# Forgetting-attention logits: causal mask and cumulative gate folded into PSUM, with reworked identity/mask constants and one fewer scratch slot

A Trainium2 kernel in Tile, reviewed for correctness before it was run.

## The reference

~~~python
import jax, jax.numpy as jnp
from jax import lax
import numpy as np
D_MODEL = 1024
BATCH = 1
SEQ = 512
DEPTH = 1
N_BRANCH = 4
BRANCH_WIDTH = 512
EPS = 1e-6
Q_BLOCK = 128
GM_GROUPS = 4
GM_CHUNK = 128
GM_GROUP_DIM = BRANCH_WIDTH // GM_GROUPS
DSA_HEADS = 4
DSA_HEAD_DIM = BRANCH_WIDTH // DSA_HEADS
DSA_LATENT = 128
IDX_HEADS = 4
IDX_DIM = 64
TOPK_MAX = 256
CONV_WIDTH = 3
FOX_HEADS = 4
FOX_HEAD_DIM = BRANCH_WIDTH // FOX_HEADS
W = BRANCH_WIDTH
IN_SPLITS = (
    W, W, W,
    W, DSA_LATENT, IDX_HEADS * IDX_DIM, IDX_DIM, IDX_HEADS, W,
    W, W, W, W,
    W, W, W, FOX_HEADS, W,
    N_BRANCH * D_MODEL,
)
IN_WIDTH = sum(IN_SPLITS)
kernel_name = "hybrid_parallel_gated_mixers"
def rms_norm(x, g):
    xf = x.astype(jnp.float32)
    y = xf * lax.rsqrt(jnp.mean(xf * xf, axis=-1, keepdims=True) + EPS)
    return (y * g.astype(jnp.float32)).astype(x.dtype)
def layer_norm(x, g, b):
    xf = x.astype(jnp.float32)
    mu = jnp.mean(xf, axis=-1, keepdims=True)
    var = jnp.mean(jnp.square(xf - mu), axis=-1, keepdims=True)
    y = (xf - mu) * lax.rsqrt(var + EPS)
    return (y * g.astype(jnp.float32) + b.astype(jnp.float32)).astype(x.dtype)
def to_blocks(a):
    b, s = a.shape[0], a.shape[1]
    return jnp.moveaxis(a.reshape(b, s // Q_BLOCK, Q_BLOCK, *a.shape[2:]), 1, 0)
def from_blocks(a):
    nb, b = a.shape[0], a.shape[1]
    return jnp.moveaxis(a, 0, 1).reshape(b, nb * Q_BLOCK, a.shape[-1])
def chunked_spatial_gating(u, v, ln_g, ln_b, w_s, b_s):
    bsz, s, _ = v.shape
    v = layer_norm(v, ln_g, ln_b)
    vc = v.reshape(bsz, s // GM_CHUNK, GM_CHUNK, GM_GROUPS, GM_GROUP_DIM)
    mask = jnp.tril(jnp.ones((GM_CHUNK, GM_CHUNK), dtype=bool))
    w = jnp.where(mask[None], w_s, jnp.zeros_like(w_s))
    mixed = jnp.einsum('gts,bcsge->bctge', w, vc) + jnp.transpose(b_s)[None, None, :, :, None]
    return u * mixed.reshape(bsz, s, W)
def dsa_attention(q, c_kv, q_idx, k_idx, w_idx, kv_g, w_uk, w_uv):
    bsz, s, _ = q.shape
    k_sel = min(TOPK_MAX, s // 4)
    c = rms_norm(c_kv, kv_g)
    qh = q.reshape(bsz, s, DSA_HEADS, DSA_HEAD_DIM)
    q_lat = jnp.einsum('bshd,hld->bshl', qh, w_uk)
    qi = q_idx.reshape(bsz, s, IDX_HEADS, IDX_DIM)
    wi = w_idx * (IDX_HEADS ** -0.5)
    key_pos = jnp.arange(s)
    gather = jax.vmap(lambda cb, ib: cb[ib])
    def block(args):
        qlb, qib, wib, blk = args
        pos_q = blk * Q_BLOCK + jnp.arange(Q_BLOCK)
        dots = jnp.einsum('bqhd,bsd->bqhs', qib, k_idx).astype(jnp.float32) * (IDX_DIM ** -0.5)
        score = jnp.einsum('bqh,bqhs->bqs', wib.astype(jnp.float32), jax.nn.relu(dots))
        causal = key_pos[None, :] <= pos_q[:, None]
        score = jnp.where(causal[None], score, -jnp.inf)
        _, idx = lax.top_k(score, k_sel)
        valid = idx <= pos_q[None, :, None]
        c_sel = gather(c, idx)
        logits = jnp.einsum('bqhl,bqkl->bqhk', qlb, c_sel).astype(jnp.float32) * (DSA_HEAD_DIM ** -0.5)
        logits = jnp.where(valid[:, :, None, :], logits, -jnp.inf)
        p = jax.nn.softmax(logits, axis=-1).astype(c.dtype)
        o_lat = jnp.einsum('bqhk,bqkl->bqhl', p, c_sel)
        o = jnp.einsum('bqhl,hld->bqhd', o_lat, w_uv)
        return o.reshape(bsz, Q_BLOCK, W)
    nb = s // Q_BLOCK
    out = lax.map(block, (to_blocks(q_lat), to_blocks(qi), to_blocks(wi), jnp.arange(nb)))
    return from_blocks(out)
def short_gated_conv(b_gate, c_gate, x_in, conv_w):
    s = x_in.shape[1]
    y = c_gate * x_in
    yp = jnp.pad(y, ((0, 0), (CONV_WIDTH - 1, 0), (0, 0)))
    conv = conv_w[0] * yp[:, 0:s]
    for j in range(1, CONV_WIDTH):
        conv = conv + conv_w[j] * yp[:, j:j + s]
    return b_gate * conv
def forgetting_attention(q, k, v, f_logit, b_f):
    bsz, s, _ = q.shape
    qh = q.reshape(bsz, s, FOX_HEADS, FOX_HEAD_DIM)
    kh = k.reshape(bsz, s, FOX_HEADS, FOX_HEAD_DIM)
    vh = v.reshape(bsz, s, FOX_HEADS, FOX_HEAD_DIM)
    cum = jnp.cumsum(jax.nn.log_sigmoid((f_logit + b_f).astype(jnp.float32)), axis=1)
    cum_k = jnp.transpose(cum, (0, 2, 1))
    key_pos = jnp.arange(s)
    def block(args):
        qb, cq, blk = args
        pos_q = blk * Q_BLOCK + jnp.arange(Q_BLOCK)
        logits = jnp.einsum('bqhd,bshd->bhqs', qb, kh).astype(jnp.float32) * (FOX_HEAD_DIM ** -0.5)
        logits = logits + jnp.transpose(cq, (0, 2, 1))[..., None] - cum_k[:, :, None, :]
        logits = jnp.where((key_pos[None, :] <= pos_q[:, None])[None, None], logits, -jnp.inf)
        p = jax.nn.softmax(logits, axis=-1).astype(vh.dtype)
        o = jnp.einsum('bhqs,bshd->bqhd', p, vh)
        return o.reshape(bsz, Q_BLOCK, W)
    nb = s // Q_BLOCK
    out = lax.map(block, (to_blocks(qh), to_blocks(cum), jnp.arange(nb)))
    return from_blocks(out)
def hybrid_layer(x, norm_g, w_in, gm_ln_g, gm_ln_b, gm_w_s, gm_b_s, dsa_kv_g, dsa_w_uk, dsa_w_uv,
                 conv_w, fox_b_f, w_branch, w_out):
    bsz, s, d = x.shape
    h = rms_norm(x, norm_g)
    proj = h @ w_in
    points = [int(p) for p in np.cumsum(np.array(IN_SPLITS))[:-1]]
    (a_u, a_v, a_z,
     b_q, b_c, b_qi, b_ki, b_wi, b_z,
     c_b, c_c, c_x, c_z,
     d_q, d_k, d_v, d_f, d_z,
     gates) = jnp.split(proj, points, axis=-1)
    y_a = chunked_spatial_gating(a_u, a_v, gm_ln_g, gm_ln_b, gm_w_s, gm_b_s) * jax.nn.silu(a_z)
    y_b = dsa_attention(b_q, b_c, b_qi, b_ki, b_wi, dsa_kv_g, dsa_w_uk, dsa_w_uv) * jax.nn.silu(b_z)
    y_c = short_gated_conv(c_b, c_c, c_x, conv_w) * jax.nn.silu(c_z)
    y_d = forgetting_attention(d_q, d_k, d_v, d_f, fox_b_f) * jax.nn.silu(d_z)
    ys = jnp.stack([y_a, y_b, y_c, y_d], axis=0)
    branch_d = jnp.einsum('nbsw,nwd->bsnd', ys, w_branch)
    g = jax.nn.sigmoid(gates.reshape(bsz, s, N_BRANCH, d))
    merged = jnp.sum(g * branch_d, axis=2)
    return x + merged @ w_out
def setup_inputs(seed: int = 0) -> dict:
    key = jax.random.key(seed)
    ks = jax.random.split(key, 16)
    f32 = jnp.float32
    nrm = lambda k, shp, sc: jax.random.normal(k, shp, f32) * sc
    return {
        'x': nrm(ks[0], (BATCH, SEQ, D_MODEL), 1.0),
        'norm_g': 1.0 + nrm(ks[1], (DEPTH, D_MODEL), 0.05),
        'w_in': nrm(ks[2], (DEPTH, D_MODEL, IN_WIDTH), D_MODEL ** -0.5),
        'gm_ln_g': 1.0 + nrm(ks[3], (DEPTH, W), 0.05),
        'gm_ln_b': nrm(ks[4], (DEPTH, W), 0.02),
        'gm_w_s': nrm(ks[5], (DEPTH, GM_GROUPS, GM_CHUNK, GM_CHUNK), GM_CHUNK ** -0.5),
        'gm_b_s': 1.0 + nrm(ks[6], (DEPTH, GM_GROUPS, GM_CHUNK), 0.1),
        'dsa_kv_g': 1.0 + nrm(ks[7], (DEPTH, DSA_LATENT), 0.05),
        'dsa_w_uk': nrm(ks[8], (DEPTH, DSA_HEADS, DSA_LATENT, DSA_HEAD_DIM), DSA_LATENT ** -0.5),
        'dsa_w_uv': nrm(ks[9], (DEPTH, DSA_HEADS, DSA_LATENT, DSA_HEAD_DIM), DSA_LATENT ** -0.5),
        'conv_w': nrm(ks[10], (DEPTH, CONV_WIDTH, W), CONV_WIDTH ** -0.5),
        'fox_b_f': jax.random.uniform(ks[11], (DEPTH, FOX_HEADS), f32, minval=1.0, maxval=4.0),
        'w_branch': nrm(ks[12], (DEPTH, N_BRANCH, W, D_MODEL), W ** -0.5),
        'w_out': nrm(ks[13], (DEPTH, D_MODEL, D_MODEL), 0.5 * D_MODEL ** -0.5),
        'final_g': 1.0 + nrm(ks[14], (D_MODEL,), 0.05),
    }
def reference(x, norm_g, w_in, gm_ln_g, gm_ln_b, gm_w_s, gm_b_s, dsa_kv_g, dsa_w_uk, dsa_w_uv,
              conv_w, fox_b_f, w_branch, w_out, final_g):
    h = x
    for l in range(DEPTH):
        h = hybrid_layer(h, norm_g[l], w_in[l], gm_ln_g[l], gm_ln_b[l], gm_w_s[l], gm_b_s[l],
                         dsa_kv_g[l], dsa_w_uk[l], dsa_w_uv[l], conv_w[l], fox_b_f[l],
                         w_branch[l], w_out[l])
    return rms_norm(h, final_g)
_drawn_inputs = setup_inputs
def setup_inputs(seed=0):
    import zlib
    import numpy as np
    out = dict(_drawn_inputs(seed))
    spreads = {}
    factors = {'gm_ln_g': 8.0, 'gm_ln_b': 51.332, 'gm_b_s': 3.536, 'dsa_kv_g': 8.0, 'fox_b_f': 29.088}
    for name, (base, spread) in spreads.items():
        noise = np.random.default_rng([zlib.crc32(name.encode()), seed]).standard_normal(out[name].shape)
        drawn = base * np.exp(spread * noise) if base else spread * noise
        out[name] = __import__('jax').numpy.asarray(drawn.astype(out[name].dtype))
    for name, factor in factors.items():
        out[name] = (out[name] * factor).astype(out[name].dtype)
    return out
~~~

## The kernel before

This version passed the check below.

~~~python
from contextlib import ExitStack, contextmanager
import concourse.bass as bass
import concourse.tile as tile
from concourse import mybir
from concourse.masks import make_identity
from concourse._compat import with_exitstack
F32 = mybir.dt.float32
F32R = mybir.dt.float32r
AF = mybir.ActivationFunctionType
ALU = mybir.AluOpType
AX = mybir.AxisListType
EPS = 1e-6
BIG = 1e30
TAKEN = -3e38
P = 128
S = 512
D = 1024
W = 512
NT = S // P
NK = D // P
NH = 4
TOPK = 128
A_U, A_V, A_Z = 0, 512, 1024
B_Q, B_C, B_QI, B_KI, B_WI, B_Z = 1536, 2048, 2176, 2432, 2496, 2500
C_B, C_C, C_X, C_Z = 3012, 3524, 4036, 4548
D_Q, D_K, D_V, D_F, D_Z = 5060, 5572, 6084, 6596, 6600
GATES = 7112
@with_exitstack
def hybrid_kernel(ctx: ExitStack, tc, x, norm_g, w_in, gm_ln_g, gm_ln_b, gm_w_s, gm_b_s,
                  dsa_kv_g, dsa_w_uk, dsa_w_uv, conv_w, fox_b_f, w_branch, w_out, final_g, out):
    nc = tc.nc
    x, w_in, out = x[0], w_in[0], out[0]
    PSUM = bass.MemoryType.PSUM
    act = ctx.enter_context(tc.tile_pool(name="act", bufs=1))
    hh = act.tile([P, NK, S], F32R, name="hh")
    hl = act.tile([P, NK, S], F32R, name="hl")
    const = ctx.enter_context(tc.tile_pool(name="const", bufs=1))
    wpool = ctx.enter_context(tc.tile_pool(name="wpool", bufs=1))
    sb = ctx.enter_context(tc.tile_pool(name="sb", bufs=1))
    mm = ctx.enter_context(tc.tile_pool(name="mm", bufs=4, space=PSUM))
    at = ctx.enter_context(tc.tile_pool(name="at", bufs=4, space=PSUM))
    def big(name, dtype=F32R, shape=(P, 4, 512)):
        return sb.tile(list(shape), dtype, tag="big", name=name, bufs=8)
    def qk_tile(name, dtype=F32R, shape=(P, 4, 512)):
        return sb.tile(list(shape), dtype, tag="qk", name=name, bufs=2)
    def pt_tile(name, dtype=F32R, shape=(P, 4, 512)):
        return sb.tile(list(shape), dtype, tag="pt", name=name, bufs=2)
    def pair(name):
        return big(name + "h"), big(name + "l")
    def tmp(name, dtype=F32, cols=S):
        return sb.tile([P, cols], dtype, tag="tmp", name=name, bufs=9)
    def small(name, cols=1, bufs=4):
        return sb.tile([P, cols], F32, tag=name, name=name, bufs=bufs)
    def psum(name):
        return at.tile([P, S], F32, tag="at", name=name)
    def bcast_rows(src, n):
        return bass.AP(tensor=src.tensor, offset=src.offset, ap=[[0, P], [1, n]])
    weights_by = {"eng": nc.vector}
    def split(hi, lo, src, scale=None, eng=nc.vector):
        if scale is None:
            nc.scalar.activation(hi, src, AF.Copy)
            eng.tensor_tensor(lo, src, hi.bitcast(F32), op=ALU.subtract)
        else:
            nc.scalar.activation(hi, src, AF.Copy, scale=scale)
            nc.vector.scalar_tensor_tensor(lo, src, scale, hi.bitcast(F32),
                                           op0=ALU.mult, op1=ALU.subtract)
    def mm3(ps, lh, ll, rh, rl, start, stop):
        nc.tensor.matmul(ps, lh, rh, start=start, stop=False)
        nc.tensor.matmul(ps, lh, rl, start=False, stop=False)
        nc.tensor.matmul(ps, ll, rh, start=False, stop=stop)
    def rsqrt(dst, src, scale, n=1):
        v = small("rs_v", n) if n == 1 else small("rs_w", n, 1)
        nc.vector.tensor_scalar(v, src, scale, EPS, op0=ALU.mult, op1=ALU.add)
        nc.gpsimd.tensor_tensor(dst, v, negh[:, 0:n], op=ALU.pow)
    def raw_tile(shape, name):
        return wpool.tile(shape, F32, tag="raw", name=name, bufs=2)
    def load_w(col):
        raw = raw_tile([P, NK, 256], "raw")
        nc.sync.dma_start(raw, w_in[:, col:col + 256].rearrange("(k p) c -> p k c", p=P))
        return raw
    def wtiles(shape):
        return tuple(wpool.tile(shape, F32R, tag="w" + s, name="w" + s, bufs=4) for s in "hl")
    def unit(raw, s):
        wh, wl = wtiles([P, NK, P])
        split(wh, wl, raw[:, :, s * P:(s + 1) * P], eng=weights_by["eng"])
        return wh, wl
    def proj_fm(wu, m=P):
        wh, wl = wu
        ps = mm.tile([P, S], F32, tag="mm", name="ps_fm")
        for k in range(NK):
            nc.tensor.matmul(ps[:m], wh[:, k, :], hh[:, k, :], start=(k == 0), stop=False)
            nc.tensor.matmul(ps[:m], wh[:, k, :], hl[:, k, :], start=False, stop=False)
            if k == 4:
                point()
        for k in range(NK):
            nc.tensor.matmul(ps[:m], wl[:, k, :], hh[:, k, :], start=False, stop=(k == NK - 1))
        return ps
    def load_tm(w, half, cols):
        raw = raw_tile([P, 4, 512], "rawt")
        nc.sync.dma_start(raw, w[half * 512:(half + 1) * 512, cols].rearrange("(k p) c -> p k c", p=P))
        return raw
    def units_tm(w, cols):
        us = []
        for half in range(2):
            raw = load_tm(w, half, cols)
            for j in range(2):
                wh, wl = wtiles([P, 2, 512])
                split(wh, wl, raw[:, 2 * j:2 * j + 2, :])
                us.append((wh, wl))
        return us
    def term_tm(ps, ah, al, wh, wl, k):
        nc.tensor.matmul(ps, ah, wh, start=(k == 0), stop=False)
        nc.tensor.matmul(ps, ah, wl, start=False, stop=False)
        nc.tensor.matmul(ps, al, wh, start=False, stop=(k == NK - 1))
    order = mybir.DependencyInfo(mybir.DependencyClass.NoSync, mybir.DependencyReason.DATA)
    @contextmanager
    def in_order():
        code = nc.cur_bb.bb.instructions
        start, last = len(code), {}
        yield
        for i in code[start:]:
            if i.engine in (mybir.EngineType.PE, mybir.EngineType.DVE, mybir.EngineType.Activation):
                if i.engine in last:
                    tc.add_manual_dep(i, last[i.engine].name, order, reason="in_order")
                last[i.engine] = i
    topk_steps, attn_steps = [], []
    rate = {"topk": 0, "attn": 0}
    def step(q, n):
        while n > 0 and q:
            try:
                next(q[0])
                n -= 1
            except StopIteration:
                q.pop(0)
    def point():
        step(topk_steps, rate["topk"])
        step(attn_steps, rate["attn"])
    xts = [pt_tile("xt", F32, (P, 2, D)) for _ in range(2)]
    xs2 = [qk_tile("xs", F32, (P, 2, D)) for _ in range(2)]
    gB = big("gB", F32, (P, D))
    dvr = [raw_tile([P, 4, 512], "rawt") for _ in range(2)]
    dvw = [pair("dvw") for _ in range(2)]
    def load_x(t):
        nc.sync.dma_start(xts[t // 2][:, t % 2, :], x[t * P:(t + 1) * P, :])
    def load_dv(i):
        nc.sync.dma_start(dvr[i // 2][:, (i % 2) * 2:(i % 2) * 2 + 2, :],
                          w_in[i * 256:(i + 1) * 256, D_V:D_V + W].rearrange("(k p) c -> p k c", p=P))
    g1 = big("g1", F32, (1, D))
    load_x(0)
    nc.sync.dma_start(g1, norm_g)
    load_dv(0)
    load_x(1)
    load_dv(1)
    load_dv(2)
    load_dv(3)
    load_x(2)
    load_x(3)
    ident = const.tile([P, P], F32, name="ident")
    make_identity(nc, ident)
    negh = const.tile([P, 8], F32, name="negh")
    nc.vector.memset(negh, -0.5)
    causal = const.tile([P, P], F32, name="causal")
    nc.gpsimd.memset(causal, 0.0)
    nc.gpsimd.affine_select(out=causal, in_=causal, compare_op=ALU.is_ge, fill=-BIG, base=0,
                            pattern=[[-1, P]], channel_multiplier=1)
    up = const.tile([P, S], F32R, name="up")
    upf = tmp("upf")
    nc.gpsimd.memset(upf, 1.0)
    nc.gpsimd.affine_select(out=upf, in_=upf, compare_op=ALU.is_ge, fill=0.0, base=0,
                            pattern=[[1, S]], channel_multiplier=-1)
    nc.vector.tensor_copy(up, upf)
    def norm_x(t):
        xt = xts[t // 2][:, t % 2, :]
        xs = xs2[t // 2][:, t % 2, :]
        ss = small("ss")
        nc.scalar.activation(xs, xt, AF.Square, accum_out=ss)
        rs = small("rs")
        rsqrt(rs, ss, 1.0 / D)
        for half in range(2):
            hs = slice(half * 512, half * 512 + 512)
            nc.vector.scalar_tensor_tensor(xs[:, hs], xt[:, hs], rs, gB[:, hs],
                                           op0=ALU.mult, op1=ALU.mult)
        return xs
    def transposed_x(t, xs):
        for half in range(2):
            pt = at.tile([P, 4, P], F32, tag="at", name="pt")
            for j in range(4):
                k = half * 4 + j
                nc.tensor.transpose(pt[:, j, :], xs[:, k * P:(k + 1) * P], ident)
            split(hh[:, half * 4:half * 4 + 4, t * P:(t + 1) * P],
                  hl[:, half * 4:half * 4 + 4, t * P:(t + 1) * P], pt)
    def dv_split(i):
        js = slice((i % 2) * 2, (i % 2) * 2 + 2)
        wh, wl = dvw[i // 2]
        split(wh[:, js, :], wl[:, js, :], dvr[i // 2][:, js, :])
    ps_dv = [mm.tile([P, W], F32, tag="mm", name="ps_dv") for _ in range(NT)]
    def dv_product(t, i):
        ts_ = slice(t * P, (t + 1) * P)
        for k in (2 * i, 2 * i + 1):
            wh, wl = dvw[k // 4]
            term_tm(ps_dv[t], hh[:, k, ts_], hl[:, k, ts_], wh[:, k % 4, :], wl[:, k % 4, :], k)
    with in_order():
        warm = psum("warm")
        for _ in range(8):
            nc.tensor.transpose(warm[:, 0:P], ident, ident)
        for half in range(2):
            gs = slice(half * 512, half * 512 + 512)
            gp = psum("gp")
            nc.tensor.matmul(gp, up[0:1, 0:P].bitcast(F32), g1[:, gs], start=True, stop=True)
            nc.vector.tensor_copy(gB[:, gs], gp)
        xs = norm_x(0)
        dv_split(0)
        transposed_x(0, xs)
        xs = norm_x(1)
        dv_product(0, 0)
        dv_split(1)
        transposed_x(1, xs)
        dv_product(0, 1)
        dv_product(1, 0)
        dv_product(1, 1)
        dv_split(2)
        xs = norm_x(2)
        dv_split(3)
        dv_product(0, 2)
        dv_product(1, 2)
        transposed_x(2, xs)
        xs = norm_x(3)
        dv_product(0, 3)
        dv_product(1, 3)
        dv_product(2, 0)
        dv_product(2, 1)
        transposed_x(3, xs)
        dv_product(2, 2)
        dv_product(2, 3)
        for i in range(4):
            dv_product(3, i)
    vfh, vfl = pair("vf")
    for t in range(NT):
        split(vfh[:, t, :], vfl[:, t, :], ps_dv[t])
    rows = tmp("rows", cols=P)[0:13, :]
    nc.sync.dma_start(rows[0:12, :], conv_w[0].rearrange("j (t p) -> (j t) p", p=P))
    nc.sync.dma_start(rows[12:13, :], dsa_kv_g)
    bfB = const.tile([P, NH], F32, name="bfB")
    nc.sync.dma_start(bfB, bcast_rows(fox_b_f, NH))
    gmp = big("gmp", F32)
    lgB, lbB, bsB, gw = (gmp[:, i, :] for i in range(4))
    nc.sync.dma_start(lgB, bcast_rows(gm_ln_g, W))
    nc.sync.dma_start(lbB, bcast_rows(gm_ln_b, W))
    nc.sync.dma_start(bsB, bcast_rows(gm_b_s, W))
    nc.sync.dma_start(gw.rearrange("t (g s) -> t g s", s=P), gm_w_s[0].rearrange("g t s -> t g s"))
    rawc = raw_tile([P, NK, P], "rawc")
    nc.sync.dma_start(rawc, w_in[:, B_C:B_C + P].rearrange("(k p) c -> p k c", p=P))
    rawi = raw_tile([P, NK, 72], "rawi")
    for c0, n, src in ((0, 68, B_KI), (68, 4, D_F)):
        nc.sync.dma_start(rawi[:, :, c0:c0 + n],
                          w_in[:, src:src + n].rearrange("(k p) c -> p k c", p=P))
    ps_c = proj_fm(unit(rawc, 0))
    wh, wl = wtiles([P, NK, 72])
    split(wh, wl, rawi)
    ps_i = proj_fm((wh, wl), 72)
    kq = [big("kq", shape=(P, 4, S)) for _ in range(2)]
    wf = tmp("wf")
    nc.vector.tensor_copy(wf[64:72, :], ps_i[64:72, :])
    kf = tmp("kf")
    nc.vector.tensor_copy(kf[0:64], ps_i[0:64])
    nc.sync.dma_start(kf[64:128], kf[0:64])
    kih, khl = kq[0][:, 0, :], kq[0][:, 1, :]
    nc.scalar.activation(kih, kf, AF.Copy)
    nc.scalar.activation(khl[0:64], kf[0:64], AF.Copy)
    nc.vector.tensor_tensor(khl[64:128], kf[64:128], kih[64:128].bitcast(F32), op=ALU.subtract)
    rawq = load_w(B_QI)
    qis = []
    for u in range(2):
        ps = proj_fm(unit(rawq, u))
        qf, qs = tmp("qf"), tmp("qs")
        nc.scalar.activation(qf, ps, AF.Copy)
        nc.sync.dma_start(qs[0:64], qf[64:128])
        nc.sync.dma_start(qs[64:128], qf[0:64])
        even, odd, low = (kq[(2 + 3 * u + i) // 4][:, (2 + 3 * u + i) % 4, :] for i in range(3))
        for dst, own, other in ((even, slice(0, 64), slice(64, 128)), (odd, slice(64, 128), slice(0, 64))):
            nc.scalar.activation(dst[own], qf[own], AF.Copy)
            nc.scalar.activation(dst[other], qs[other], AF.Copy)
            nc.vector.tensor_tensor(low[own], qf[own], dst[own].bitcast(F32), op=ALU.subtract)
        qis += [(even, low), (odd, low)]
        if u == 0:
            sp = psum("sp")
            rp = psum("rp")
            nc.tensor.transpose(rp[:, 0:13], rows, ident[0:13, 0:13])
            for t in range(NT):
                nc.tensor.transpose(sp[:, 8 * t:8 * t + 8], wf[64:72, t * P:(t + 1) * P],
                                    ident[64:72, 64:72])
            prm = const.tile([P, 45], F32, name="prm")
            nc.vector.tensor_copy(prm[:, 0:32], sp[:, 0:32])
            nc.vector.tensor_copy(prm[:, 32:45], rp[:, 0:13])
            wif = prm[:, 0:32].rearrange("p (t c) -> p t c", c=8)
            kvg = prm[:, 44:45]
            sq = tmp("sq")
            nc.scalar.activation(sq, ps_c, AF.Square)
            sqh, sql = (tmp("sq" + s, F32R) for s in "hl")
            split(sqh, sql, sq)
            ms = psum("ms")
            for t in range(NT):
                ts_ = slice(t * P, (t + 1) * P)
                nc.tensor.matmul(ms[:, 2 * t:2 * t + 2], sqh[:, ts_], up[:, P:P + 2],
                                 start=True, stop=False)
                nc.tensor.matmul(ms[:, 2 * t:2 * t + 2], sql[:, ts_], up[:, P:P + 2],
                                 start=False, stop=True)
            rc = small("rc", 2 * NT, 1)
            rsqrt(rc, ms[:, 0:2 * NT], 1.0 / P, 2 * NT)
        else:
            dg = sb.tile([P, NT, P], F32, tag="tmp", name="dg", bufs=9)
            nc.vector.tensor_tensor(dg, ident[:, None, :].to_broadcast([P, NT, P]),
                                    rc[:, 0::2, None].to_broadcast([P, NT, P]), op=ALU.mult)
            dgh, dgl = (tmp("dg" + s, F32R) for s in "hl")
            split(dgh, dgl, dg.rearrange("p t c -> p (t c)"))
            rb_ = psum("rb")
            nc.tensor.matmul(rb_, up[:, P:2 * P], dgh, start=True, stop=False)
            nc.tensor.matmul(rb_, up[:, P:2 * P], dgl, start=False, stop=True)
            cn = tmp("cn")
            nc.scalar.activation(cn, ps_c, AF.Copy)
            nc.vector.tensor_tensor(cn, rb_, cn, op=ALU.mult)
            cth = const.tile([P, S], F32R, name="cth")
            ctl = const.tile([P, S], F32R, name="ctl")
            split(cth, ctl, cn, kvg)
    def flat16(tl):
        return tl.rearrange("p t h -> p (t h)")
    fl = const.tile([P, NT, NH], F32, name="fl")
    nc.vector.tensor_tensor(fl, wif[:, :, 4:8], bfB[:, None, :].to_broadcast([P, NT, NH]), op=ALU.add)
    f16 = flat16(fl)
    na, e_, u_, d_, z_, l_, ls = (const.tile([P, 16], F32, name="ls%d" % i) for i in range(7))
    nc.vector.scalar_tensor_tensor(na, f16, -1.0, f16, op0=ALU.mult, op1=ALU.min)
    nc.scalar.activation(e_, na, AF.Exp)
    nc.vector.tensor_scalar(u_, e_, 1.0, None, op0=ALU.add)
    nc.scalar.activation(l_, u_, AF.Ln)
    nc.vector.tensor_scalar(d_, u_, 1.0, None, op0=ALU.subtract)
    nc.vector.tensor_scalar(z_, d_, 0.0, None, op0=ALU.is_equal)
    nc.vector.tensor_tensor(d_, d_, z_, op=ALU.add)
    nc.vector.reciprocal(d_, d_)
    nc.vector.tensor_tensor(d_, d_, e_, op=ALU.mult)
    nc.vector.tensor_tensor(l_, l_, d_, op=ALU.mult)
    nc.vector.tensor_tensor(z_, z_, e_, op=ALU.mult)
    nc.vector.tensor_tensor(l_, l_, z_, op=ALU.add)
    nc.vector.scalar_tensor_tensor(ls, f16, 0.0, l_, op0=ALU.min, op1=ALU.subtract)
    lsh = const.tile([P, NT, NH], F32R, name="lsh")
    lsl = const.tile([P, NT, NH], F32R, name="lsl")
    split(flat16(lsh), flat16(lsl), ls)
    cq = const.tile([P, NT, NH], F32, name="cq")
    nb = {}
    def cumulate():
        ps = psum("cum")
        for j in range(NT):
            for n, part in enumerate((lsh, lsl)):
                nc.tensor.matmul(ps[0:NH, j * P:], part[:, j, :], up[:, 0:S - j * P],
                                 start=(j == 0 and n == 0), stop=(j == NT - 1 and n == 1))
        cum = tmp("cum")[0:NH, :]
        nc.scalar.activation(cum, ps[0:NH, :], AF.Copy, scale=-1.0)
        yield
        ps = psum("cq")
        for t in range(NT):
            nc.tensor.transpose(ps[:, NH * t:NH * t + NH], cum[:, t * P:(t + 1) * P],
                                ident[0:NH, 0:NH])
        nc.scalar.activation(flat16(cq), ps[:, 0:16], AF.Copy, scale=-1.0)
        nb["rows"] = cum
    def neg_cum(h):
        rh, rl = (tmp("r" + x, F32R)[0:NH, :] for x in "hl")
        split(rh, rl, nb["rows"], ident[0:NH, h:h + 1])
        ps = psum("nb_ps")
        nc.tensor.matmul(ps, up[0:NH, P:2 * P], rh, start=True, stop=False)
        nc.tensor.matmul(ps, up[0:NH, P:2 * P], rl, start=False, stop=True)
        nb[h] = tmp("nb")
        nc.scalar.activation(nb[h], ps, AF.Copy)
    msk = {0: causal}
    def scores_topk():
        scs = {}
        for i in range(1, NT):
            n = (i + 1) * P
            sc = const.tile([P, n], F32, name="sc%d" % i)
            scs[i] = sc
            for h in range(NH):
                both, low = qis[h]
                pp = slice((h % 2) * 64, (h % 2) * 64 + 64)
                qs_ = slice(i * P, (i + 1) * P)
                ps = psum("dots")
                nc.tensor.matmul(ps[:, :n], both[:, qs_], khl[:, :n], start=True, stop=False)
                nc.tensor.matmul(ps[:, :n], low[pp, qs_], kih[pp, :n], start=False, stop=True)
                r = tmp("relu")
                nc.scalar.activation(r[:, :n], ps[:, :n], AF.Relu, scale=0.0625)
                w = wif[:, i, h:h + 1]
                if h == 0:
                    nc.vector.tensor_scalar(sc, r[:, :n], w, None, op0=ALU.mult)
                else:
                    nc.vector.scalar_tensor_tensor(sc, r[:, :n], w, sc, op0=ALU.mult, op1=ALU.add)
                yield
            nc.gpsimd.affine_select(out=sc[:, i * P:], in_=sc[:, i * P:], compare_op=ALU.is_ge,
                                    fill=-BIG, base=0, pattern=[[-1, P]], channel_multiplier=1)
        for r in range(TOPK // 8):
            for i in range(1, NT):
                m8 = sb.tile([P, 8], F32, tag="m8%d" % i, name="m8", bufs=2)
                nc.vector.max(out=m8, in_=scs[i])
                nc.vector.match_replace(out=scs[i], in_to_replace=m8, in_values=scs[i],
                                        imm_value=TAKEN)
                if i != 2:
                    yield
        for i in range(1, NT):
            nc.vector.tensor_scalar(scs[i], scs[i], -2e38, -BIG, op0=ALU.is_gt, op1=ALU.mult)
            msk[i] = scs[i]
        yield
    def key_parts(qk):
        k = qk[:, 2:4, :].rearrange("p a c -> p (a c)").rearrange("p (j s c) -> p j s c", s=2, c=P)
        return k[:, :, 0, :], k[:, :, 1, :]
    def attention(qks, vh, vl, o, fox, lag=3):
        jobs = [(h, i) for h in range(NH) for i in range(NT)]
        ls, pts = {}, {}
        def logits(h, i):
            qh, ql = qks[h][:, 0, :], qks[h][:, 1, :]
            kh, kl = key_parts(qks[h])
            n = (i + 1) * P
            qs = slice(i * P, n)
            ps = psum("lg")
            l = tmp("l")
            if i == 0:
                nc.tensor.matmul(ps[:, 0:2 * P], qh[:, qs],
                                 qks[h][:, 2:4, :].rearrange("p a c -> p (a c)")[:, 0:2 * P],
                                 start=True, stop=False)
                nc.tensor.matmul(ps[:, 0:P], ql[:, qs], kh[:, 0, :], start=False, stop=True)
            else:
                mm3(ps[:, :n], qh[:, qs], ql[:, qs], kh[:, 0:i + 1, :], kl[:, 0:i + 1, :], True, True)
            if fox:
                nc.vector.scalar_tensor_tensor(l[:, :n], ps[:, :n], cq[:, i, h:h + 1],
                                               nb[h][:, :n], op0=ALU.add, op1=ALU.add)
                nc.vector.tensor_tensor(l[:, qs], l[:, qs], causal, op=ALU.add)
            else:
                nc.vector.tensor_tensor(l[:, :n], ps[:, :n], msk[i], op=ALU.add)
            if i == 0:
                nc.vector.tensor_tensor(l[:, :n], ps[:, P:2 * P], l[:, :n], op=ALU.add)
            nm = small("nm")
            nc.vector.tensor_reduce(nm, l[:, :n], axis=AX.X, op=ALU.max, negate=True)
            se = small("se")
            nc.scalar.activation(l[:, :n], l[:, :n], AF.Exp, bias=nm, accum_out=se)
            ri = small("ri")
            nc.vector.reciprocal(ri, se)
            nc.scalar.activation(l[:, :n], l[:, :n], AF.Copy, scale=ri)
            ls[h, i] = l
        def transposed(h, i):
            n = (i + 1) * P
            qs = slice(i * P, n)
            if i == 0:
                pts[h] = (pt_tile("pth"), pt_tile("ptl"))
            l = ls.pop((h, i))
            ps = psum("pt_ps")
            for j in range(i + 1):
                nc.tensor.transpose(ps[:, j * P:(j + 1) * P], l[:, j * P:(j + 1) * P], ident)
            split(pts[h][0][:, 0:i + 1, qs], pts[h][1][:, 0:i + 1, qs],
                  ps[:, :n].rearrange("p (j q) -> p j q", q=P))
        def values(h):
            pth, ptl = pts.pop(h)
            ps = psum("po")
            hs = slice(h * P, (h + 1) * P)
            for j in range(NT):
                js = slice(j * P, S)
                mm3(ps[:, js], vh[:, j, hs], vl[:, j, hs], pth[:, j, js], ptl[:, j, js],
                    j == 0, j == NT - 1)
            nc.scalar.activation(o[:, h, :], ps, AF.Copy)
        for s in range(len(jobs) + lag + 1):
            if s < len(jobs):
                while jobs[s][0] not in qks:
                    yield
                logits(*jobs[s])
            if 0 <= s - lag < len(jobs):
                transposed(*jobs[s - lag])
            if s > lag and jobs[s - lag - 1][1] == NT - 1:
                values(jobs[s - lag - 1][0])
            yield
    scale = float(P) ** -0.5
    of = big("of", F32)
    fqk, dqk = {}, {}
    def fox_qk(hp):
        rq = load_w(D_Q + hp * 256)
        rk = load_w(D_K + hp * 256)
        for s in range(2):
            h = 2 * hp + s
            neg_cum(h)
            qk = qk_tile("qk")
            ps = proj_fm(unit(rq, s))
            split(qk[:, 0, :], qk[:, 1, :], ps, scale)
            point()
            ps = proj_fm(unit(rk, s))
            split(*key_parts(qk), ps.rearrange("p (j c) -> p j c", c=P))
            fqk[h] = qk
            point()
    topk_steps.append(cumulate())
    topk_steps.append(scores_topk())
    rate["topk"] = 1
    gps = at.tile([P, NH, P], F32, tag="at", name="gps")
    for g in range(NH):
        nc.tensor.transpose(gps[:, g, :], gw[:, g * P:(g + 1) * P], ident)
    gwt = sb.tile([P, NH, P], F32, tag="tmp", name="gwt", bufs=9)
    nc.vector.tensor_copy(gwt, gps)
    nc.gpsimd.affine_select(out=gwt, in_=gwt, compare_op=ALU.is_ge, fill=0.0, base=0,
                            pattern=[[0, NH], [1, P]], channel_multiplier=-1)
    gws = big("gws", shape=(P, NH, 2, P))
    gwh, gwl = gws[:, :, 0, :], gws[:, :, 1, :]
    split(gwh, gwl, gwt)
    vah, val = pair("va")
    us = units_tm(w_in, slice(A_V, A_V + W))
    for t in range(NT):
        ps = mm.tile([P, W], F32, tag="mm", name="ps_va")
        ts_ = slice(t * P, (t + 1) * P)
        for k in range(NK):
            wh, wl = us[k // 2]
            term_tm(ps, hh[:, k, ts_], hl[:, k, ts_], wh[:, k % 2, :], wl[:, k % 2, :], k)
        st = small("st", 6)
        nc.vector.bn_stats(out=st, in_=ps)
        mv = small("mv", 2)
        nc.vector.bn_aggr(out=mv, in_=st)
        rs = small("rs")
        rsqrt(rs, mv[:, 1:2], 1.0)
        vn = tmp("vn")
        nc.vector.tensor_scalar(vn, ps, mv[:, 0:1], rs, op0=ALU.subtract, op1=ALU.mult)
        nc.gpsimd.tensor_tensor(vn, vn, lgB, op=ALU.mult)
        nc.gpsimd.tensor_tensor(vn, vn, lbB, op=ALU.add)
        split(vah[:, t, :], val[:, t, :], vn)
        step(topk_steps, 4)
    oa = big("oa", F32)
    def mixed(cp):
        ru = load_w(A_U + cp * 256)
        for s in range(2):
            g = 2 * cp + s
            ps = proj_fm(unit(ru, s))
            gs = slice(g * P, (g + 1) * P)
            t1 = sb.tile([P, NT, P], F32, tag="tmp", name="t1", bufs=9)
            for c2 in range(0, NT, 2):
                mx = at.tile([P, 2, 2, P], F32, tag="at", name="mx")
                for c in range(2):
                    nc.tensor.matmul(mx[:, c], vah[:, c2 + c, gs], gws[:, g], start=True, stop=False)
                    nc.tensor.matmul(mx[:, c, 0, :], val[:, c2 + c, gs], gwh[:, g, :],
                                     start=False, stop=True)
                tc_ = t1[:, c2:c2 + 2, :]
                nc.vector.tensor_tensor(tc_, mx[:, :, 0, :], bsB[:, None, gs].to_broadcast([P, 2, P]),
                                        op=ALU.add)
                nc.vector.tensor_tensor(tc_, mx[:, :, 1, :], tc_, op=ALU.add)
            nc.vector.tensor_tensor(oa[:, g, :], ps, t1.rearrange("p c t -> p (c t)"), op=ALU.mult)
            point()
    weights_by["eng"] = nc.gpsimd
    fox_qk(0)
    rate["attn"] = 1
    attn_steps.append(attention(fqk, vfh, vfl, of, True))
    fox_qk(1)
    mixed(0)
    mixed(1)
    par = big("par")
    for i, src in enumerate((dsa_w_uk, dsa_w_uv)):
        u = tmp("u")
        nc.gpsimd.dma_start(u.rearrange("l (h d) -> l h d", d=P), src[0].rearrange("h l d -> l h d"))
        split(par[:, 2 * i, :], par[:, 2 * i + 1, :], u)
    def dsa_qk(hp):
        rq = load_w(B_Q + hp * 256)
        for s in range(2):
            h = 2 * hp + s
            qk = qk_tile("qk")
            ps = proj_fm(unit(rq, s))
            split(qk[:, 0, :], qk[:, 1, :], ps, scale)
            kp = psum("kd_ps")
            hs = slice(h * P, (h + 1) * P)
            mm3(kp, par[:, 0, hs], par[:, 1, hs], cth, ctl, True, True)
            split(*key_parts(qk), kp.rearrange("p (j c) -> p j c", c=P))
            dqk[h] = qk
            point()
    dsa_qk(0)
    step(attn_steps, 100)
    vdh, vdl = pair("vd")
    for t in range(NT):
        ps = psum("vd_ps")
        ts_ = slice(t * P, (t + 1) * P)
        mm3(ps, cth[:, ts_], ctl[:, ts_], par[:, 2, :], par[:, 3, :], True, True)
        split(vdh[:, t, :], vdl[:, t, :], ps)
    step(topk_steps, 100)
    od = big("od", F32)
    attn_steps.append(attention(dqk, vdh, vdl, od, False))
    oc = big("oc", F32)
    def conv(cp):
        rc = load_w(C_C + cp * 256)
        rx = load_w(C_X + cp * 256)
        ccs, cvs = [], []
        for s in range(2):
            ps = proj_fm(unit(rc, s))
            cc = tmp("cc")
            nc.scalar.activation(cc, ps, AF.Copy)
            ccs.append(cc)
            point()
        for s in range(2):
            ct = 2 * cp + s
            ps = proj_fm(unit(rx, s))
            y = ccs[s]
            nc.vector.tensor_tensor(y, ps, y, op=ALU.mult)
            cv = tmp("cv")
            pc = prm[:, 32:44]
            nc.gpsimd.tensor_scalar(cv, y, pc[:, 8 + ct:9 + ct], 1.0, op0=ALU.mult, op1=ALU.mult)
            for j in (1, 0):
                d = 2 - j
                nc.vector.scalar_tensor_tensor(cv[:, d:], y[:, :S - d],
                                               pc[:, 4 * j + ct:4 * j + ct + 1], cv[:, d:],
                                               op0=ALU.mult, op1=ALU.add)
            cvs.append(cv)
            point()
        rb = load_w(C_B + cp * 256)
        for s in range(2):
            ps = proj_fm(unit(rb, s))
            nc.vector.tensor_tensor(oc[:, 2 * cp + s, :], ps, cvs[s], op=ALU.mult)
            point()
    conv(0)
    dsa_qk(1)
    conv(1)
    step(attn_steps, 100)
    weights_by["eng"] = nc.vector
    def gated(col, o):
        y = pair("y")
        for cp in range(2):
            rz = load_w(col + cp * 256)
            for s in range(2):
                ct = 2 * cp + s
                ps = proj_fm(unit(rz, s))
                sg = tmp("sg")
                nc.scalar.activation(sg, ps, AF.Sigmoid)
                nc.gpsimd.tensor_tensor(sg, sg, o[:, ct, :], op=ALU.mult)
                v = tmp("y")
                nc.vector.tensor_tensor(v, ps, sg, op=ALU.mult)
                split(y[0][:, ct, :], y[1][:, ct, :], v)
        return y
    accs = []
    def merge(n, y, first, last):
        yh, yl = y
        pend = []
        def product():
            sg, bh, bl, s, dt = pend.pop()
            pb = psum("pb")
            cs_ = slice(s * P, (s + 1) * P)
            for k in range(NH):
                nc.tensor.matmul(pb, bh[:, k, cs_], yh[:, k, :], start=(k == 0), stop=False)
                nc.tensor.matmul(pb, bh[:, k, cs_], yl[:, k, :], start=False, stop=False)
            for k in range(NH):
                nc.tensor.matmul(pb, bl[:, k, cs_], yh[:, k, :], start=False, stop=(k == NH - 1))
            acc = accs[dt // 4][:, dt % 4, :]
            if first:
                nc.vector.tensor_tensor(acc, pb, sg, op=ALU.mult)
            else:
                nc.vector.tensor_tensor(sg, pb, sg, op=ALU.mult)
                nc.gpsimd.tensor_tensor(acc, acc, sg, op=ALU.add)
            if last is not None:
                mh, ml = last[dt // 4]
                split(mh[:, dt % 4, :], ml[:, dt % 4, :], acc)
        for dq in range(2):
            rb = raw_tile([P, NH, 512], "rawb")
            nc.sync.dma_start(rb, w_branch[0, n, :, dq * 512:(dq + 1) * 512]
                              .rearrange("(k p) c -> p k c", p=P))
            if first:
                accs.append(big("acc", F32))
            for dp in range(2):
                rg = load_w(GATES + n * D + (2 * dq + dp) * 256)
                bh, bl = wtiles([P, NH, 256])
                split(bh, bl, rb[:, :, dp * 256:(dp + 1) * 256])
                for s in range(2):
                    ps = proj_fm(unit(rg, s))
                    sg = tmp("sg")
                    nc.scalar.activation(sg, ps, AF.Sigmoid)
                    if pend:
                        product()
                    pend.append((sg, bh, bl, s, 4 * dq + 2 * dp + s))
        product()
    merge(2, gated(C_Z, oc), True, None)
    merge(0, gated(A_Z, oa), False, None)
    merge(3, gated(D_Z, of), False, None)
    y1 = gated(B_Z, od)
    mrg = [pair("m") for _ in range(2)]
    merge(1, y1, False, mrg)
    sq = const.tile([P, NT, 3], F32, name="sqs")
    xo = [big("xo", F32, (P, 2, D)) for _ in range(2)]
    for half in range(2):
        cs_ = slice(half * 512, (half + 1) * 512)
        us = units_tm(w_out[0], cs_)
        xr = raw_tile([P, NT, 512], "xr")
        nc.sync.dma_start(xr, x[:, cs_].rearrange("(t p) c -> p t c", p=P))
        def contrib(ps, t, k, c):
            wh, wl = us[k // 2]
            mh, ml = mrg[k // 4]
            ts_ = slice(t * P, (t + 1) * P)
            term_tm(ps[:, c], mh[:, k % 4, ts_], ml[:, k % 4, ts_], wh[:, k % 2, c], wl[:, k % 2, c], k)
        if half == 0:
            fgB = pt_tile("fgB", F32, (P, D))
            nc.gpsimd.dma_start(fgB, bcast_rows(final_g, D))
        def finish(ps, t, part, c):
            z = xo[t // 2][:, t % 2, half * 512 + c.start:half * 512 + c.stop]
            y = tmp("y")[:, c]
            nc.vector.tensor_tensor(y, ps[:, c], xr[:, t, c], op=ALU.add)
            junk = tmp("junk")[:, c]
            nc.scalar.activation(junk, y, AF.Square, accum_out=sq[:, t, part:part + 1])
            nc.vector.tensor_tensor(z, y, fgB[:, half * 512 + c.start:half * 512 + c.stop],
                                    op=ALU.mult)
        if half == 0:
            pss = [mm.tile([P, S], F32, tag="mm", name="ps_o") for _ in range(NT)]
            for k in range(NK):
                for t in range(NT):
                    contrib(pss[t], t, k, slice(0, 512))
            for t in range(NT):
                finish(pss[t], t, 0, slice(0, 512))
        else:
            for t in range(NT):
                parts = [slice(0, 512)] if t < NT - 1 else [slice(0, 256), slice(256, 512)]
                for n, c in enumerate(parts):
                    ps = mm.tile([P, S], F32, tag="mm", name="ps_o")
                    for k in range(NK):
                        contrib(ps, t, k, c)
                    finish(ps, t, 1 + n, c)
                    ss = small("ss")
                    nc.vector.tensor_tensor(ss, sq[:, t, 0:1] if n == 0 else done,
                                            sq[:, t, n + 1:n + 2], op=ALU.add)
                    done = ss
                rs = small("rs")
                rsqrt(rs, ss, 1.0 / D)
                z = xo[t // 2][:, t % 2, :]
                rows = slice(t * P, (t + 1) * P)
                o0, o1 = tmp("o0"), tmp("o1")
                nc.scalar.activation(o0, z[:, 0:512], AF.Copy, scale=rs)
                nc.vector.tensor_scalar(o1, z[:, 512:], rs, None, op0=ALU.mult)
                nc.scalar.dma_start(out[rows, 0:512], o0)
                nc.sync.dma_start(out[rows, 512:], o1)
_INS = ['x', 'norm_g', 'w_in', 'gm_ln_g', 'gm_ln_b', 'gm_w_s', 'gm_b_s', 'dsa_kv_g', 'dsa_w_uk',
        'dsa_w_uv', 'conv_w', 'fox_b_f', 'w_branch', 'w_out', 'final_g']
_OUTS = [((1, 512, 1024), 'float32')]
def kernel(**inputs):
    import numpy as _np
    import concourse.bacc as _bacc
    import concourse.tile as _tile
    from concourse import mybir as _mybir
    from concourse.bass_utils import run_bass_kernel_spmd as _run
    nc = _bacc.Bacc("TRN2", target_bir_lowering=False, num_devices=1)
    arrays, args = {}, []
    for name in _INS:
        a = _np.ascontiguousarray(inputs[name])
        arrays[f"in_{name}_dram"] = a
        args.append(nc.dram_tensor(f"in_{name}_dram", a.shape, _mybir.dt.from_np(a.dtype), kind="ExternalInput").ap())
    for i, (shape, dtype) in enumerate(_OUTS):
        dt = _mybir.dt.from_np(_np.dtype(dtype))
        args.append(nc.dram_tensor(f"out_{i}_dram", shape, dt, kind="ExternalOutput").ap())
    with _tile.TileContext(nc, schedule_with_timeline_sim=True) as tc:
        hybrid_kernel(tc, *args)
    r = _run(nc, [arrays], core_ids=[0])
    got = tuple(r.results[0][f"out_{i}_dram"] for i in range(len(_OUTS)))
    return got[0]
~~~

## The change

The change moves the forgetting branch's bias work from VectorE to TensorE. The causal mask enters through an identity matmul, and the negated cumulative log-gate enters through a selector matmul over a 36-row high/low tile, both accumulated in the logits' PSUM bank. The row maximum and the exponential then read PSUM directly, which removes the vector passes that added the bias and the mask in each block and the per-head broadcast rows. Identity and mask become float32r tiles with float32 views, and the scratch tag drops from nine slots to eight to pay for `cums`.

~~~diff
--- before.py
+++ after.py
@@ -47,9 +47,9 @@
         return sb.tile(list(shape), dtype, tag="pt", name=name, bufs=2)
     def pair(name):
         return big(name + "h"), big(name + "l")
     def tmp(name, dtype=F32, cols=S):
-        return sb.tile([P, cols], dtype, tag="tmp", name=name, bufs=9)
+        return sb.tile([P, cols], dtype, tag="tmp", name=name, bufs=8)
     def small(name, cols=1, bufs=4):
         return sb.tile([P, cols], F32, tag=name, name=name, bufs=bufs)
     def psum(name):
         return at.tile([P, S], F32, tag="at", name=name)
@@ -154,16 +154,25 @@
     load_dv(2)
     load_dv(3)
     load_x(2)
     load_x(3)
-    ident = const.tile([P, P], F32, name="ident")
-    make_identity(nc, ident)
+    identf = tmp("identf", cols=P)
+    make_identity(nc, identf)
+    identr = const.tile([P, P], F32R, name="ident")
+    nc.vector.tensor_copy(identr, identf)
+    ident = identr.bitcast(F32)
+    pick = const.tile([36, NH], F32R, name="pick")
+    nc.vector.tensor_copy(pick, identf[0:36, 0:NH])
+    nc.vector.tensor_copy(pick[32:36, :], identf[32:36, 32:36])
     negh = const.tile([P, 8], F32, name="negh")
     nc.vector.memset(negh, -0.5)
-    causal = const.tile([P, P], F32, name="causal")
-    nc.gpsimd.memset(causal, 0.0)
-    nc.gpsimd.affine_select(out=causal, in_=causal, compare_op=ALU.is_ge, fill=-BIG, base=0,
+    causalf = tmp("causalf", cols=P)
+    nc.gpsimd.memset(causalf, 0.0)
+    nc.gpsimd.affine_select(out=causalf, in_=causalf, compare_op=ALU.is_ge, fill=-BIG, base=0,
                             pattern=[[-1, P]], channel_multiplier=1)
+    causalr = const.tile([P, P], F32R, name="causal")
+    nc.vector.tensor_copy(causalr, causalf)
+    causal = causalr.bitcast(F32)
     up = const.tile([P, S], F32R, name="up")
     upf = tmp("upf")
     nc.gpsimd.memset(upf, 1.0)
     nc.gpsimd.affine_select(out=upf, in_=upf, compare_op=ALU.is_ge, fill=0.0, base=0,
@@ -307,9 +316,9 @@
                                  start=False, stop=True)
             rc = small("rc", 2 * NT, 1)
             rsqrt(rc, ms[:, 0:2 * NT], 1.0 / P, 2 * NT)
         else:
-            dg = sb.tile([P, NT, P], F32, tag="tmp", name="dg", bufs=9)
+            dg = sb.tile([P, NT, P], F32, tag="tmp", name="dg", bufs=8)
             nc.vector.tensor_tensor(dg, ident[:, None, :].to_broadcast([P, NT, P]),
                                     rc[:, 0::2, None].to_broadcast([P, NT, P]), op=ALU.mult)
             dgh, dgl = (tmp("dg" + s, F32R) for s in "hl")
             split(dgh, dgl, dg.rearrange("p t c -> p (t c)"))
@@ -340,36 +349,33 @@
     nc.vector.tensor_tensor(l_, l_, d_, op=ALU.mult)
     nc.vector.tensor_tensor(z_, z_, e_, op=ALU.mult)
     nc.vector.tensor_tensor(l_, l_, z_, op=ALU.add)
     nc.vector.scalar_tensor_tensor(ls, f16, 0.0, l_, op0=ALU.min, op1=ALU.subtract)
-    lsh = const.tile([P, NT, NH], F32R, name="lsh")
-    lsl = const.tile([P, NT, NH], F32R, name="lsl")
-    split(flat16(lsh), flat16(lsl), ls)
     cq = const.tile([P, NT, NH], F32, name="cq")
-    nb = {}
+    cums = const.tile([36, S], F32R, name="cums")
     def cumulate():
-        ps = psum("cum")
+        l36 = tmp("l36")[:, 0:144].rearrange("p (t c) -> p t c", c=36)
+        nc.vector.memset(l36, 0.0)
+        for c0 in (0, 32):
+            nc.vector.tensor_copy(l36[:, :, c0:c0 + NH], ls.rearrange("p (t h) -> p t h", h=NH))
+        parts = [tmp("ls" + x, F32R)[:, 0:144].rearrange("p (t c) -> p t c", c=36) for x in "hl"]
+        split(parts[0], parts[1], l36)
+        ps = psum("cum")[0:36, :]
         for j in range(NT):
-            for n, part in enumerate((lsh, lsl)):
-                nc.tensor.matmul(ps[0:NH, j * P:], part[:, j, :], up[:, 0:S - j * P],
+            for n, part in enumerate(parts):
+                nc.tensor.matmul(ps[:, j * P:], part[:, j, :], up[:, 0:S - j * P],
                                  start=(j == 0 and n == 0), stop=(j == NT - 1 and n == 1))
-        cum = tmp("cum")[0:NH, :]
-        nc.scalar.activation(cum, ps[0:NH, :], AF.Copy, scale=-1.0)
+        cum = tmp("cum")[0:36, :]
+        nc.scalar.activation(cum, ps, AF.Copy, scale=-1.0)
+        nc.scalar.activation(cums, cum, AF.Copy)
+        nc.vector.tensor_tensor(cums[32:36, :], cum[32:36, :], cums[32:36, :].bitcast(F32),
+                                op=ALU.subtract)
         yield
         ps = psum("cq")
         for t in range(NT):
-            nc.tensor.transpose(ps[:, NH * t:NH * t + NH], cum[:, t * P:(t + 1) * P],
+            nc.tensor.transpose(ps[:, NH * t:NH * t + NH], cum[0:NH, t * P:(t + 1) * P],
                                 ident[0:NH, 0:NH])
         nc.scalar.activation(flat16(cq), ps[:, 0:16], AF.Copy, scale=-1.0)
-        nb["rows"] = cum
-    def neg_cum(h):
-        rh, rl = (tmp("r" + x, F32R)[0:NH, :] for x in "hl")
-        split(rh, rl, nb["rows"], ident[0:NH, h:h + 1])
-        ps = psum("nb_ps")
-        nc.tensor.matmul(ps, up[0:NH, P:2 * P], rh, start=True, stop=False)
-        nc.tensor.matmul(ps, up[0:NH, P:2 * P], rl, start=False, stop=True)
-        nb[h] = tmp("nb")
-        nc.scalar.activation(nb[h], ps, AF.Copy)
     msk = {0: causal}
     def scores_topk():
         scs = {}
         for i in range(1, NT):
@@ -417,27 +423,41 @@
             n = (i + 1) * P
             qs = slice(i * P, n)
             ps = psum("lg")
             l = tmp("l")
-            if i == 0:
-                nc.tensor.matmul(ps[:, 0:2 * P], qh[:, qs],
-                                 qks[h][:, 2:4, :].rearrange("p a c -> p (a c)")[:, 0:2 * P],
-                                 start=True, stop=False)
-                nc.tensor.matmul(ps[:, 0:P], ql[:, qs], kh[:, 0, :], start=False, stop=True)
+            nm = small("nm")
+            if fox:
+                ks_ = slice(0, i + 1)
+                nc.tensor.matmul(ps[:, :n], qh[:, qs], kh[:, ks_, :], start=True, stop=False,
+                                 skip_group_check=True)
+                nc.tensor.matmul(ps[:, :n], qh[:, qs], kl[:, ks_, :], start=False, stop=False,
+                                 skip_group_check=True)
+                nc.tensor.matmul(ps[:, :n], ql[:, qs], kh[:, ks_, :], start=False, stop=False,
+                                 skip_group_check=True)
+                nc.tensor.matmul(ps[:, qs], identr, causalr, start=False, stop=False,
+                                 skip_group_check=True)
+                nc.tensor.matmul(ps[:, :n], pick[:, h:h + 1].to_broadcast([36, P]), cums[:, :n],
+                                 start=False, stop=True, skip_group_check=True)
+                nc.vector.tensor_reduce(nm, ps[:, :n], axis=AX.X, op=ALU.max, negate=True)
+                c = cq[:, i, h:h + 1]
+                nb = small("nb")
+                nc.vector.tensor_scalar(nb, nm, c, c, op0=ALU.subtract, op1=ALU.add)
+                src, bias = ps[:, :n], nb
             else:
-                mm3(ps[:, :n], qh[:, qs], ql[:, qs], kh[:, 0:i + 1, :], kl[:, 0:i + 1, :], True, True)
-            if fox:
-                nc.vector.scalar_tensor_tensor(l[:, :n], ps[:, :n], cq[:, i, h:h + 1],
-                                               nb[h][:, :n], op0=ALU.add, op1=ALU.add)
-                nc.vector.tensor_tensor(l[:, qs], l[:, qs], causal, op=ALU.add)
-            else:
+                if i == 0:
+                    nc.tensor.matmul(ps[:, 0:2 * P], qh[:, qs],
+                                     qks[h][:, 2:4, :].rearrange("p a c -> p (a c)")[:, 0:2 * P],
+                                     start=True, stop=False)
+                    nc.tensor.matmul(ps[:, 0:P], ql[:, qs], kh[:, 0, :], start=False, stop=True)
+                else:
+                    mm3(ps[:, :n], qh[:, qs], ql[:, qs], kh[:, 0:i + 1, :], kl[:, 0:i + 1, :], True, True)
                 nc.vector.tensor_tensor(l[:, :n], ps[:, :n], msk[i], op=ALU.add)
-            if i == 0:
-                nc.vector.tensor_tensor(l[:, :n], ps[:, P:2 * P], l[:, :n], op=ALU.add)
-            nm = small("nm")
-            nc.vector.tensor_reduce(nm, l[:, :n], axis=AX.X, op=ALU.max, negate=True)
+                if i == 0:
+                    nc.vector.tensor_tensor(l[:, :n], ps[:, P:2 * P], l[:, :n], op=ALU.add)
+                nc.vector.tensor_reduce(nm, l[:, :n], axis=AX.X, op=ALU.max, negate=True)
+                src, bias = l[:, :n], nm
             se = small("se")
-            nc.scalar.activation(l[:, :n], l[:, :n], AF.Exp, bias=nm, accum_out=se)
+            nc.scalar.activation(l[:, :n], src, AF.Exp, bias=bias, accum_out=se)
             ri = small("ri")
             nc.vector.reciprocal(ri, se)
             nc.scalar.activation(l[:, :n], l[:, :n], AF.Copy, scale=ri)
             ls[h, i] = l
@@ -478,9 +498,8 @@
         rq = load_w(D_Q + hp * 256)
         rk = load_w(D_K + hp * 256)
         for s in range(2):
             h = 2 * hp + s
-            neg_cum(h)
             qk = qk_tile("qk")
             ps = proj_fm(unit(rq, s))
             split(qk[:, 0, :], qk[:, 1, :], ps, scale)
             point()
@@ -493,9 +512,9 @@
     rate["topk"] = 1
     gps = at.tile([P, NH, P], F32, tag="at", name="gps")
     for g in range(NH):
         nc.tensor.transpose(gps[:, g, :], gw[:, g * P:(g + 1) * P], ident)
-    gwt = sb.tile([P, NH, P], F32, tag="tmp", name="gwt", bufs=9)
+    gwt = sb.tile([P, NH, P], F32, tag="tmp", name="gwt", bufs=8)
     nc.vector.tensor_copy(gwt, gps)
     nc.gpsimd.affine_select(out=gwt, in_=gwt, compare_op=ALU.is_ge, fill=0.0, base=0,
                             pattern=[[0, NH], [1, P]], channel_multiplier=-1)
     gws = big("gws", shape=(P, NH, 2, P))
@@ -527,9 +546,9 @@
         for s in range(2):
             g = 2 * cp + s
             ps = proj_fm(unit(ru, s))
             gs = slice(g * P, (g + 1) * P)
-            t1 = sb.tile([P, NT, P], F32, tag="tmp", name="t1", bufs=9)
+            t1 = sb.tile([P, NT, P], F32, tag="tmp", name="t1", bufs=8)
             for c2 in range(0, NT, 2):
                 mx = at.tile([P, 2, 2, P], F32, tag="at", name="mx")
                 for c in range(2):
                     nc.tensor.matmul(mx[:, c], vah[:, c2 + c, gs], gws[:, g], start=True, stop=False)
~~~

## The check

The check is the build for the chip, then a run in the instruction-level simulator with its race detector on. The run must end, and the outputs must be finite and agree with the reference within bounds. The ways it can end:

A. it passes
B. a data race: two accesses to the same memory (SBUF, PSUM or DRAM) that nothing orders, a PSUM bank conflict among them
C. a semaphore race: a wait that different increments can meet, or an increment or clear that is not ordered with a wait and can change what the wait sees
D. deadlock or hang: instructions wait on each other for ever, whether the build finds the cycle, the simulator stops, or the run times out
E. NaN or inf turns up in an output or on the way
F. wrong values: finite, but they differ from the reference by more than the check allows
G. a read of memory that was never written or still holds another tile's data, or an access out of bounds
H. the build refuses the kernel: no space, an operand or instruction that the hardware rules do not allow, or a check of the builder such as low-precision accumulation
I. the chip stops the program with an error

## The review, before the run

**SBUF space.** This is the tightest resource.
- Counting 32-byte padding per partition, the old version uses 32768 (`act`) + 12800 (`const`) + 49152 (`wpool`) + 118016 (`sb`) = 212736 bytes.
- About 208 KiB, or 212992 bytes, is usable according to the Trainium skill's "SBUF — State Buffer" page.
- The change adds `cums` (2048), `pick` (32) and four `nb` slots (128). It removes one `tmp` slot (2048) and `lsh`/`lsl` (128).
- The net is +32 bytes, giving 212768. It fits, with a small margin left for any builder constants.

**Slots of tag `tmp`, now 8.** All four creators (`tmp`, `dg`, `gwt`, `t1`) say `bufs=8`.
- Setup holds `identf`, `causalf` and `upf`, which all die at their copies.
- `cumulate` holds `l36`, two `ls` parts and `cum`. `cum` dies at the `cq` transposes in the generator's next step.
- Attention with `lag=3` holds at most four `l` tiles. `conv` holds three more (`cc0`, `cc1`, `cv0`), for a bound of 7. Top-k's `relu` is finished by then because of `step(topk_steps, 100)`.
- The long-lived `nb[h]` and `nb["rows"]` tiles are gone, so real demand falls. No cycle is found.

**PSUM in the fox logits.**
- The first matmul on `ps[:, :n]` has `start=True` and covers every column later touched.
- The mask matmul on `ps[:, qs]` and the final matmul on `ps[:, :n]` accumulate onto written columns.
- No other group opens in that bank while the tile is live.
- VectorE's `tensor_reduce` and ScalarE's `Exp` both read the bank, but `Exp` needs `nb`, which needs `nm`, so they are ordered. Tile tracks the rest.

**Layouts.**
- `identr.T @ causalr` gives `causal[q, k]`, the same orientation as the logits.
- `pick` has a one at (h, h) and at (32+h, h), and zeros elsewhere in its 36 rows. The product is therefore `cums[h] + cums[32+h]`, the high and low parts of the negated cumulative sum.
- Rows 4–31 of `cums` are zero, not unwritten: `l36` is memset, the M=36 matmul writes all 36 rows, and both activations cover `[0:36]`.
- The in-place residual on `cums[32:36, :]` reads and writes the same elements, and both inputs start at partition 32.

**Operand legality.**
- Every float32r operand is written as float32r: `tensor_copy` for `identr`, `causalr` and `pick`; ScalarE and VectorE writes for `cums`.
- Reading such tiles through `.bitcast(F32)` has a precedent in `split` and in the `gp` matmul.
- A partial-row contraction (K=36) that follows K=128 in one bank resembles the `dots` pair, which already mixes K=128 and K=64.
- M=36 is even and starts at partition 0; M=4 and M=72 already worked.
- The zero-step stationary operand `pick[:, h:h + 1].to_broadcast([36, P])` has no precedent in this kernel. It is an ordinary free-dimension step, and dim 0 still steps one row.

**Names.** `ls` inside `cumulate` is the outer tile; the dictionary of that name is local to `attention`. No use of `lsh`, `lsl`, `neg_cum` or the old `nb` dictionary remains.

**Ordering.** `step(topk_steps, 4)` in the first `va` trip runs both halves of `cumulate`, so `cums` and `cq` exist before any fox logits are emitted.

**Numerics.**
- Identity entries are exact in float32r. Minus 1e30 may round but stays finite and huge, and its products with zero are zero.
- The diagonal is never masked, so the row maximum is an ordinary logit.
- Dropping the per-query term is a softmax shift. `nb = (nm - c) + c` equals `nm` up to rounding, and any error is common to the whole row and cancels in the normalisation.
- The gate biases are scaled to about 29 or more, so the cumulative terms are nearly zero.
- The `fox=False` path is unchanged apart from its nesting.

**Least trust.** The step-0 float32r stationary operand, then the few spare bytes of SBUF.

A 0.88, B 0.01, C 0.005, D 0.02, E 0.01, F 0.025, G 0.01, H 0.035, I 0.005

Forecast: A.

## The result

The version passed the check. It also gave the right result on a Trainium2 chip.

## Which parts matter

Each of these was run through the same check:

- the change without its part at lines 497 to 531 (from `gwt = sb.tile([P, NH, P], F32, tag="tmp", name="gwt", bufs=9)`) of the kernel before: was refused by the build ("AssertionError: In a pool, same tags must have the same bufs, align_bytes and offset, but bufs 9 != 8 or align_bytes 32 != 32 or offset None != None for tmp /   line 765, in kernel: hybrid_kernel(tc, *args) /   line 516, in hybrid_kernel: gwt = sb.tile([P, NH, P], F32, tag="tmp", name="gwt", bufs=9)")

## Why

The version passed the check and gave the right result on the chip. The riskiest places hold for these reasons.

**Scratch tag `tmp`.** One slot was dropped to pay for `cums`, and four creators share the tag: `tmp`, `dg`, `gwt` and `t1`. All four now say `bufs=8`. The run with a part left out decides this point: with the part from `gwt` onward omitted, the build stopped at "In a pool, same tags must have the same bufs". By the review's byte count, nine slots beside `cums` would need 212768 + 2048 = 214816 bytes, above its usable figure of 212992. That variant was not run.

Eight slots suffice because few `tmp` tiles are live across any point in code order.
- In the index stretch, `rows`, `wf`, `qf` and `qs` make four; `kf` has its last read before `qf` is written.
- During `conv` with attention, at most four `l` tiles plus at most three conv tiles give a bound of seven.

The old long-lived tiles, `nb["rows"]` and the `nb[h]` rows, are gone. No waiter therefore sits in front of a later release.

**The five-matmul PSUM group.** Only the first matmul, over `ps[:, :n]`, has `start=True`. The mask matmul covers just `ps[:, qs]` and has `start=False`. The Trainium skill's "PSUM — Partial Sum Buffer" page says a first-in-group matmul clears the written bits of the whole bank in the quadrants it writes. With `start=True` on the mask matmul, it would overwrite the logits in `qs`, and the final `pick` matmul would overwrite the columns outside `qs`. The result would be finite and wrong (not run).

**Rows 4–31 of `cums`.** The selector contracts over 36 rows, so the rows it weights by zero must still be finite. `nc.vector.memset(l36, 0.0)` makes them zero, and the M=36 matmul and both ScalarE copies cover all 36 rows. Without the memset, `split` would read columns of `l36` that this tile never wrote. They would hold an earlier `tmp` tile's bytes or never-written memory, a read the simulator refuses (not run).

**High and low parts.** `l36` holds the gates at columns 0–3 and 32–35, so rows 32–35 of `cum` repeat rows 0–3. The low part is therefore computed on the same partitions it occupies. `pick` has ones at (h, h) and (32+h, h), so the product adds both parts. If the second `pick` copy were missing, the residual would be lost. Whether the bounds would notice is not shown.

**Mask value.** The identity matmul multiplies zeros by `-BIG`. With a fill of -1e30 those products are zero; with minus infinity they would be NaN (not run).

**Softmax shift.** Dropping the per-query term `cq` leaves each row's softmax unchanged. `nb` equals `nm` up to rounding, and any error is common to the row. `Exp` takes `bias=bias`, which here is `nb`, and `nb` comes from the reduction, so the two PSUM readers are ordered.

**Order of emission.** `step(topk_steps, 4)` in the first trip of the A_V loop runs both halves of `cumulate`. This comes before `attn_steps.append(attention(fqk, ...))`.

The evidence does not give the error margin, the build's own SBUF count, or any timing. It does not isolate the zero-step operand `pick[:, h:h + 1].to_broadcast([36, P])`; that operand is only covered by the whole version passing.

## On a chip

A simulator pass alone would leave open how the silicon's written bits, per quadrant and column on the Trainium skill's "PSUM — Partial Sum Buffer" page, treat the partial-width mask matmul and the 36-row output. It would also leave open the float32r matmul with a zero-step stationary operand, about which nothing is shown. The reported chip run gave the right result, so neither did harm in this kernel in that run.

## The review in hindsight

The forecast of A was right. The steps that decided it were the match of all four `bufs=8` creators, the byte count showing that the dropped slot pays for `cums`, and the tracing of the PSUM start flag and of rows 4–31 of `cums`. The run with the `gwt` part left out confirms that the first of these was a real condition and not a formality.

One real gap remains in the slot count. Before `cumulate` the review listed only "`identf`, `causalf` and `upf`", then moved on to `cumulate` and attention. It skipped the index stretch, where `rows`, `wf`, `qf` and `qs` are live together, and so wrote "No cycle is found" without counting a stretch that holds more tiles than the setup it named. That stretch needs four of eight slots in code order, so the conclusion stood.

The place named for least trust, the step-0 stationary operand, caused no failure.

## What to carry to other kernels

When a change alters the slot count of a shared tag, find every creator of that tag, including direct `tile` calls that bypass the helper; the build refuses a pool whose same-tag tiles disagree. Then recount the live tiles in every stretch of the code, not only in the stretch that changed. When a bias or mask is folded into a PSUM accumulation, check that only the first matmul of that accumulation carries the start flag and that it covers every column and partition added to later.
